# A change to a kernel

A Trainium2 kernel in raw Bass. Each change is traced through the code before it is run; then its result is given, and at the end why.

## The inputs

From the reference program:

~~~python
D_MODEL = 2048
BATCH = 1
SEQ = 256
DEPTH = 1
HEAD_DIM = 128
N_MIX_HEADS = D_MODEL // HEAD_DIM
NSA_HEADS = N_MIX_HEADS // 2
NSA_KV_GROUPS = 2
NSA_HPG = NSA_HEADS // NSA_KV_GROUPS
NSA_CMP_STRIDE = 16
NSA_CMP_LEN = 2 * NSA_CMP_STRIDE
NSA_SEL_BLOCK = 64
NSA_TOPN = 16
NSA_WINDOW = 512
NSA_FORCE_BONUS = 1.0e4
MOBA_HEADS = N_MIX_HEADS - NSA_HEADS
MOBA_BLOCK = 256
MOBA_TOPK = 3
Q_BLK = 64
MEM_LEN = 256
XA_HEADS = 4
XA_DIM = 128
PEER_HEADS = 8
PEER_NKEYS = 128
PEER_NEXPERTS = PEER_NKEYS * PEER_NKEYS
PEER_QDIM = 256
PEER_TOPK = 16
PEER_TOK_BLK = 128
DN_ALPHA = (2 * DEPTH) ** 0.25
DN_BETA = (8 * DEPTH) ** -0.25
LN_EPS = 1e-5
NSA_Q_COLS = NSA_HEADS * HEAD_DIM
NSA_KV_COLS = NSA_KV_GROUPS * HEAD_DIM
NSA_GATE_COLS = NSA_HEADS * 3
MOBA_COLS = MOBA_HEADS * HEAD_DIM
IN_SPLITS = [NSA_Q_COLS] + [NSA_KV_COLS] * 6 + [NSA_GATE_COLS] + [MOBA_COLS] * 3
IN_COLS = sum(IN_SPLITS)
kernel_name = 'nsa_moba_peer_deepnorm_hybrid'
def setup_inputs(seed: int = 0) -> dict:
    key = jax.random.key(seed)
    ks = jax.random.split(key, 24)
    nrm = lambda k, shape, s: jax.random.normal(k, shape, jnp.float32) * s
    L = DEPTH
    return {
        'x': nrm(ks[0], (BATCH, SEQ, D_MODEL), 1.0),
        'mem': nrm(ks[1], (BATCH, MEM_LEN, D_MODEL), 1.0),
        'w_in': nrm(ks[2], (L, D_MODEL, IN_COLS), D_MODEL ** -0.5),
        'cmp_pe_k': nrm(ks[3], (L, NSA_CMP_LEN, HEAD_DIM), 0.1),
        'cmp_w1_k': nrm(ks[4], (L, NSA_CMP_LEN, HEAD_DIM, HEAD_DIM), (NSA_CMP_LEN * HEAD_DIM) ** -0.5),
        'cmp_w2_k': nrm(ks[5], (L, HEAD_DIM, HEAD_DIM), HEAD_DIM ** -0.5),
        'cmp_pe_v': nrm(ks[6], (L, NSA_CMP_LEN, HEAD_DIM), 0.1),
        'cmp_w1_v': nrm(ks[7], (L, NSA_CMP_LEN, HEAD_DIM, HEAD_DIM), (NSA_CMP_LEN * HEAD_DIM) ** -0.5),
        'cmp_w2_v': nrm(ks[8], (L, HEAD_DIM, HEAD_DIM), HEAD_DIM ** -0.5),
        'w_out': nrm(ks[9], (L, NSA_Q_COLS + MOBA_COLS, D_MODEL), DN_BETA * (NSA_Q_COLS + MOBA_COLS) ** -0.5),
        'ln1_g': 1.0 + nrm(ks[10], (L, D_MODEL), 0.01),
        'ln1_b': nrm(ks[11], (L, D_MODEL), 0.01),
        'xa_wq': nrm(ks[12], (L, D_MODEL, XA_HEADS * XA_DIM), D_MODEL ** -0.5),
        'xa_wkv': nrm(ks[13], (L, D_MODEL, 2 * XA_HEADS * XA_DIM), D_MODEL ** -0.5),
        'xa_wo': nrm(ks[14], (L, XA_HEADS * XA_DIM, D_MODEL), DN_BETA * (XA_HEADS * XA_DIM) ** -0.5),
        'ln2_g': 1.0 + nrm(ks[15], (L, D_MODEL), 0.01),
        'ln2_b': nrm(ks[16], (L, D_MODEL), 0.01),
        'peer_wq': nrm(ks[17], (L, D_MODEL, PEER_HEADS * PEER_QDIM), D_MODEL ** -0.5),
        'peer_subkeys': nrm(ks[18], (L, PEER_HEADS, 2, PEER_NKEYS, PEER_QDIM // 2), (PEER_QDIM // 2) ** -0.5),
        'peer_u': nrm(ks[19], (L, PEER_NEXPERTS, D_MODEL), D_MODEL ** -0.5),
        'peer_v': nrm(ks[20], (L, PEER_NEXPERTS, D_MODEL), DN_BETA),
        'ln3_g': 1.0 + nrm(ks[21], (L, D_MODEL), 0.01),
        'ln3_b': nrm(ks[22], (L, D_MODEL), 0.01),
    }
def setup_inputs(seed=0):
    import zlib
    import numpy as np
    out = dict(_drawn_inputs(seed))
    spreads = {}
    factors = {'cmp_pe_k': 7.832, 'ln3_g': 5.529, 'ln3_b': 5.651}
    for name, (base, spread) in spreads.items():
        noise = np.random.default_rng([zlib.crc32(name.encode()), seed]).standard_normal(out[name].shape)
        drawn = base * np.exp(spread * noise) if base else spread * noise
        out[name] = __import__('jax').numpy.asarray(drawn.astype(out[name].dtype))
    for name, factor in factors.items():
        out[name] = (out[name] * factor).astype(out[name].dtype)
    return out
~~~

## The kernel

This version passes the check below. Parts that the changes do not touch are left out, as marked.

~~~python
from contextlib import ExitStack
import concourse.bass as bass
from concourse import mybir
F32 = mybir.dt.float32
F32R = mybir.dt.float32r
U32 = mybir.dt.uint32
ALU = mybir.AluOpType
ACT = mybir.ActivationFunctionType
AX_X = mybir.AxisListType.X
P = 128
T = 256
TT = T // P
D = 2048
KO = D // P
NQ = D // 512
HD = 128
NSA_H, MOBA_H, GROUPS = 8, 8, 2
CMP_STRIDE, CMP_LEN = 16, 32
N_CMP = T // CMP_STRIDE - 1
XA_H = 4
PEER_H, NKEYS, TOPK = 8, 128, 16
SCALE = float(HD) ** -0.5
ALPHA = 2.0 ** 0.25
EPS = 1e-5
MASKED = -1.0e30
TAKEN = -3.0e38
SLOPES = [2.0 ** (-(i + 1) / 2.0) for i in range(16)]
S_KC = 0
S_W1K = 8
S_NQ = 10
S_W1V = 18
S_GATE = 20
S_V = 21
S_MQK = 33
S_WOUT = 49
S_XK = 65
S_XV = 69
S_XQ = 73
S_XO = 77
S_PQ = 81
EARLY_G = 5
S_U0 = 97
S_V0 = S_U0 + 8 * EARLY_G
S_PEER = S_V0 + 8 * EARLY_G
GROUPS_P = 16
LATE_G = GROUPS_P - EARLY_G
PER_G = 16
N_SLOTS = S_PEER + LATE_G * PER_G
N_EARLY = 8 * EARLY_G
R = 4
AHEAD = R - 1
RP = 8
RV = 4
RH = 3
RL = 5
U_SPLIT = 8
PER_S = U_SPLIT + 8
ND = 192
NS = T - ND
PAIRS = PEER_H * TOPK
GATHERS = PAIRS * NS // P
BUFS = 3
N_NQ, N_GATE, N_MQK, N_XK, N_XQ, N_PQ, N_U = 8, 16, 17, 33, 37, 41, 57
B_KS, B_KW, B_NQ, B_MQ = 0, 2, 4, 12
A_X = 4
A_MIX = A_X + 4
A_MEM = A_MIX + 4
A_H1 = A_MEM + 8
A_XO = A_H1 + XA_H
A_H2 = A_XO + 8
PLAIN = (S_W1K, S_W1K + 1, S_W1V, S_W1V + 1)
UNITS = 24
DEEP = 3
QUAD = 4
STAGE_T = 16
SQ = STAGE_T // QUAD
N_STAGE = ND // STAGE_T
QUADS = ND // QUAD
WHILE_LOADING = 4
CHOICE_S = 8 * EARLY_G - QUADS // 4 - WHILE_LOADING
GELU_G = 7
GELU_I = 7
H2_AT = 31
V_FIRST = 5
IN_EXP, IN_CHOICE = 3, 4
IN_G, IN_LOADING, IN_V0, IN_LATE = 15, 2, 20, 9
IN_LATE_U = 3
class Steps:
    def __init__(self, eng, sem):
        self.eng, self.sem, self.n = eng, sem, 0
    def done(self, ins):
        ins.then_inc(self.sem, 1)
        self.n += 1
    def settle(self):
        self.eng.wait_ge(self.sem, self.n)
def build(nc, a):
    with ExitStack() as ctx:
        def sb(name, shape, dt=F32, c=ctx):
            return c.enter_context(nc.sbuf_tensor(name, shape, dt))
        def sem(name):
            return ctx.enter_context(nc.semaphore(name))
        bank = [ctx.enter_context(nc.psum_tensor(f"bank{i}", [P, 512], F32)) for i in range(8)]
        with ExitStack() as c0:
            ring_raw = sb("ring_raw", [P, R, 2048], c=c0)
            ring_hi = sb("ring_hi", [P, R, 2048], F32R, c0)
            ring_lo = sb("ring_lo", [P, R, 2048], F32R, c0)
            act_split = sb("act_split", [P, KO, 2, T], F32R, c0)
# ... lines 108 to 114 left out
        early = sb("early", [P, 32, T])
        rows = sb("rows", [P, BUFS, D])
        hrow = sb("hrow", [P, D])
        ident = sb("ident", [P, P])
# ... lines 119 to 123 left out
        with ExitStack() as c0:
            CW = T + 16
# ... lines 126 to 172 left out
        with ExitStack() as c2:
            pq = sb("pq", [P, 16, T], c=c2)
        with ExitStack() as c2:
            stage = sb("stage", [P, 2, P, STAGE_T], c=c2)
        split_b = sb("split_b", [P, 2, 2048], F32R)
        with ExitStack() as c2:
            accC = sb("accC", [P, D], c=c2)
        h2T = sb("h2T", [P, KO, ND])
        idxT = sb("idxT", [P, 3, T])
        iota_row = sb("iota_row", [P, P])
        eidx = sb("eidx", [P, GATHERS], U32)
        gpair = sb("gpair", [P, GATHERS])
        apair = sb("apair", [P, GATHERS])
        wpair = sb("wpair", [P, GATHERS])
        fold = sb("fold", [P, NS + P])
        with ExitStack() as c3:
            sv = sb("sv", [P, 16, TOPK], c=c3)
            si = sb("si", [P, 16, TOPK], U32, c3)
            sif = sb("sif", [P, 16, TOPK], F32, c3)
            tv = sb("tv", [P, TT, PEER_H, TOPK], c=c3)
            tj = sb("tj", [P, PEER_H, TOPK], U32, c3)
            tji = sb("tji", [P, 2, PEER_H, TOPK], U32, c3)
            tjf = sb("tjf", [P, 2, PEER_H, TOPK], F32, c3)
            pick = sb("pick", [P, TT, 3, PEER_H, TOPK], c=c3)
            eixf = sb("eixf", [P, PAIRS], c=c3)
            eix = sb("eix", [P, PAIRS], U32, c3)
            gsum = sb("gsum", [P, TT, PEER_H], c=c3)
            subk = sb("subk", [P, 16, P], c=c3)
            sc = sb("sc", [P, 16, P], c=c3)
        with ExitStack() as c3:
            oh1 = sb("oh1", [P, 2, QUAD, P], c=c3)
            oh2 = sb("oh2", [P, 2, QUAD, P], c=c3)
        with ExitStack() as c3:
            w_split = sb("w_split", [P, 8, 2 * ND + NS], F32R, c3)
            wt = sb("wt", [P, 2, ND], c=c3)
            gbuf = sb("gbuf", [P, 2, N_STAGE, 8, STAGE_T], F32, c3)
            ga = sb("ga", [P, 2, ND], c=c3)
        actT_hi, actT_lo = act_split[:, :, 0, :], act_split[:, :, 1, :]
        SQUARES = [P, PEER_H, TOPK, TOPK]
        def early_chunk(k):
            flat = early[:].rearrange("p c t -> p (c t)")
            return flat[:, k * ND:(k + 1) * ND]
        def raw_slot(n):
            if n < N_EARLY:
                return experts[:, n % RP, :], x_part[n % RP], n // RP + 1
            if n < 2 * N_EARLY:
                m = n - N_EARLY
                return experts[:, m % RV, :], x_part[m % RV], N_EARLY // RP + m // RV + 1
            k = n - 2 * N_EARLY
            if k % RL < RV:
                return experts[:, k % RL, :], x_part[k % RL], N_EARLY // RP + N_EARLY // RV + k // RL + 1
            return late_raw[:], late_part, k // RL + 1
        def split_slot(m):
            if m < N_EARLY:
                return N_EARLY + m
            g, i = (m - N_EARLY) // PER_S, (m - N_EARLY) % PER_S
            return 2 * N_EARLY + PER_G * g + (i if i < U_SPLIT else i + 8 - U_SPLIT)
        def split_u(g, i):
            return N_EARLY + PER_S * (g - EARLY_G) + i
        def split_v(g, i):
            return N_EARLY + PER_S * (g - EARLY_G) + U_SPLIT + i
        def plain_u(g, i):
            return N_EARLY + (8 - U_SPLIT) * (g - EARLY_G) + i - U_SPLIT
        def split(m):
            slot = split_b[:] if m % RH == 0 else split_a[:, m % RH - 1]
            return slot[:, 0, :], slot[:, 1, :]
        cand = pq[:, 0:8, :].rearrange("p h (i j) -> p h i j", i=TOPK)
        hot = pq[:, 8:16, :].rearrange("p h (i j) -> p h i j", i=TOPK)
        landed = [sem(f"landed{r}") for r in range(R)]
        first_landed = [[sem(f"first_landed{r}{q}") for q in range(3)] + [landed[r]] for r in range(2)]
        first_hi = sem("first_hi")
        first_lo = sem("first_lo")
        hi_ready = sem("hi_ready")
        lo_ready = sem("lo_ready")
        slots_done = sem("slots_done")
        tb_out = sem("tb_out")
        block_half = sem("block_half")
        blocks_ready = sem("blocks_ready")
        gate_psum = sem("gate_psum")
        act_nb = sem("act_nb")
        dve_nb = sem("dve_nb")
        x_landed = [sem(f"x_landed{i}") for i in range(4)]
        const_landed = sem("const_landed")
        mem_landed = sem("mem_landed")
        res_landed = sem("res_landed")
        gb_landed = sem("gb_landed")
        subk_landed = sem("subk_landed")
        act_hi = sem("act_hi")
# ... lines 261 to 344 left out
        gdram = nc.dram_tensor("gate_matrix", (P, N_STAGE, P, STAGE_T), F32, kind="Internal").ap()
# ... lines 346 to 390 left out
        def _(pool):
# ... lines 392 to 399 left out
            st.done(pool.affine_select(out=ident[:], in_=ident[:], compare_op=ALU.not_equal, fill=1.0, base=0,
                                       pattern=[[-1, P]], channel_multiplier=1))
            st.done(pool.affine_select(out=dist[:, 0:P], in_=dist[:, 0:P], compare_op=ALU.is_ge, fill=MASKED, base=0,
                                       pattern=[[-1, P]], channel_multiplier=1))
            st.done(pool.affine_select(out=dist[:, P:384], in_=dist[:, P:384], compare_op=ALU.is_ge, fill=MASKED, base=P,
                                       pattern=[[-1, T]], channel_multiplier=1))
            for ap, fill in ((distc, MASKED), (maskc, 0.0)):
                st.done(pool.affine_select(out=ap[:], in_=ap[:], compare_op=ALU.is_ge, fill=fill, base=-(CMP_LEN - 1),
                                           pattern=[[P, TT], [0, NSA_H], [-CMP_STRIDE, 16]], channel_multiplier=1))
            st.settle()
            for h in range(NSA_H):
                pool.tensor_scalar(distc[:, :, h, :], distc[:, :, h, :], SLOPES[2 * h], None, ALU.mult).then_inc(consts, 1)
            pool.wait_ge(act_lo, A_X)
            pool.dma_start(pe_raw[:], a["peT"]).then_inc(const_landed, 16)
            pool.dma_start(w2[:], a["w2"]).then_inc(const_landed, 16)
            for u in range(UNITS):
                pool.wait_ge(r_ready, u + 1)
                for t, (c0, c1) in enumerate(((0, P), (P, 384))):
                    pool.tensor_scalar(z[:, u % DEEP, c0:c1], z[:, u % DEEP, c0:c1], rr[:, u % DEEP, t:t + 1], None,
                                       ALU.mult).then_inc(p_ready, 1)
            pool.wait_ge(act_lo, A_MIX)
            pool.dma_start(hres[:], a["x"]).then_inc(res_landed, 16)
            pool.dma_start(mem_raw[:], a["memT"]).then_inc(mem_landed, 16)
            for k in range(2):
                if k:
                    pool.wait_ge(ln_ready, 8)
                for j, name in enumerate((f"ln{k + 1}_g", f"ln{k + 1}_b")):
                    pool.dma_start(gb[:, j, :], a[name].partition_broadcast(P)).then_inc(gb_landed, 16)
            pool.wait_ge(ln_ready, 16)
            pool.wait_ge(slots_done, S_PQ + 1)
            pool.dma_start(subk[:], a["subkT"]).then_inc(subk_landed, 16)
            pool.iota(iota_row[:], [[1, P]], base=0, channel_multiplier=0, allow_small_or_imprecise_dtypes=True).then_inc(consts, 1)
            pool.wait_ge(slots_done, S_U0)
            for half in range(2):
                pool.dma_start(hrow[half * NS:(half + 1) * NS, :], hres[NS:P, 1, :]).then_inc(hrow_landed, 16)
            pool.wait_ge(eix_ready, 1)
            for half in range(2):
                pool.dma_start(eidx[half * NS:(half + 1) * NS, :],
                               eix[NS:P, half * GATHERS:(half + 1) * GATHERS]).then_inc(eidx_landed, 16)
            pool.wait_ge(eidx_landed, 32)
            for n in range(2 * GATHERS):
                if n >= BUFS:
                    pool.wait_ge(row_used, n - BUFS + 1)
                if n == 2 * BUFS:
                    pool.wait_ge(pick_ready, TT)
                    for half in range(2):
                        pool.dma_start(gpair[half * NS:(half + 1) * NS, :],
                                       pick[NS:P, 1, 2].rearrange("p h k -> p (h k)")[:, half * GATHERS:(half + 1) * GATHERS]
                                       ).then_inc(gpair_landed, 16)
                table, k = (a["peer_u"], n) if n < GATHERS else (a["peer_v"], n - GATHERS)
                pool.indirect_dma_start(rows[:, n % BUFS, :], None, table,
                                        bass.IndirectOffsetOnAxis(ap=eidx[:, k:k + 1], axis=0)).then_inc(row_landed[n % BUFS], 16)
            pool.wait_ge(row_used, 2 * GATHERS)
            for j, name in enumerate(("ln3_g", "ln3_b")):
                pool.dma_start(gb3[:, j, :], a[name].partition_broadcast(P)).then_inc(gb_landed, 16)
        @block.tensor
        def _(pe):
            PASSES = ((0, 0), (0, 1), (1, 0))
            ring = (ring_hi, ring_lo)
            act = (actT_hi, actT_lo)
            def block_slot(s, n, lap=None, fresh=None, tiles=(0, KO), compressed=None):
                if tiles[0] == 0 and s > 1:
                    pe.wait_ge(lo_ready, s + 1 if lap is None else lap + (s + 1))
                for k in range(*tiles):
                    if compressed is not None:
# ... lines 465 to 494 left out
            def pair(m):
                return bank[2 + 2 * (m % 2)], bank[3 + 2 * (m % 2)]
# ... lines 497 to 502 left out
            def compress(kv, l):
                half, j = l // 16, l % 16
                s = (S_W1K, S_W1V)[kv] + half
                if l == 0:
                    pe.wait_ge(blocks_ready, kv + 1)
                if j == 0:
                    pe.wait_ge(landed[s % R], 16 * (s // R + 1))
                last = pe.matmul(bank[6 + kv][:, 0:32], ring_raw[:, s % R, j * P:(j + 1) * P], blocks[:, l, :],
                                 start=(l == 0), stop=(l == CMP_LEN - 1))
                if j == 15:
                    last.then_inc(slots_done, 1)
# ... lines 514 to 553 left out
            def scores(u):
                qb, kb, _, _ = units[u]
                out = bank[4 + u % 2]
                pe.matmul(out[:, 0:P], qkT[:, qb, 0:P], qkT[:, kb, 0:P], start=True, stop=True)
                pe.matmul(out[:, P:384], qkT[:, qb, P:T], qkT[:, kb, :], start=True, stop=True).then_inc(s_ready, 1)
            def turn(u):
                pe.wait_ge(p_ready, 2 * (u + 1))
                if u >= 2:
                    pe.wait_ge(pt_out, u - 1)
                for i in range(3):
                    last = pe.transpose(bank[6 + u % 2][:, i * P:(i + 1) * P], z[:, u % DEEP, i * P:(i + 1) * P], ident[:])
                last.then_inc(pt_done, 1)
# ... lines 566 to 581 left out
            def moba_blocks(upto):
                nonlocal done
                while done < min(upto, 2 * MOBA_H):
                    pe.wait_ge(tb_out, N_MQK + done - 1)
                    block_slot(S_MQK + done, N_MQK + done)
                    done += 1
# ... lines 588 to 616 left out
            def turn_residual(kq, banks, ready):
                pe.wait_ge(ln_ready, ready)
                for t in range(TT):
                    for i in range(4):
                        k = 4 * kq + i
                        last = pe.transpose(bank[banks[t]][:, i * P:(i + 1) * P], hres[:, t, k * P:(k + 1) * P], ident[:])
                    last.then_inc(ht_done, 1)
# ... lines 624 to 630 left out
            def turn_weights(h):
                pe.wait_ge(xp_ready, 2 * (h + 1))
                if h >= 2:
                    pe.wait_ge(xt_out, h - 1)
                for kb in range(2):
                    for t in range(TT):
                        c = kb * T + t * P
                        last = pe.transpose(bank[6 + h % 2][:, c:c + P], xp[:, h, t * T + kb * P:t * T + kb * P + P], ident[:])
                last.then_inc(xt_done, 1)
            def cross_scores(h):
                pe.wait_ge(tb_out, N_XQ + h + 1)
                for t in range(TT):
                    last = pe.matmul(bank[2 + h][:, t * T:(t + 1) * T], xq[:, h, t * P:(t + 1) * P], xk[:, h, :],
                                     start=True, stop=True)
                last.then_inc(xs_ready, 1)
# ... lines 646 to 696 left out
            def early_slot(k, tiles=(0, KO)):
                if tiles[0] == 0:
                    pe.wait_ge(tb_out, N_U + k - 1)
                    pe.wait_ge(x_part[k % RP], 16 * (k // RP + 1))
                for ko in range(*tiles):
                    last = pe.matmul(bank[(N_U + k) % 2][:, 0:ND], experts[:, k % RP, ko * P:(ko + 1) * P], h2T[:, ko, :],
                                     start=(ko == 0), stop=(ko == KO - 1))
                if tiles[1] == KO:
                    last.then_inc(u_done, 1)
# ... lines 706 to 725 left out
            def split_products(c, hi, lo, whole, j, first, final, fresh=False):
                rest = bank[C_BANK + j]
                pe.matmul(whole[:, :], w_split[:, c, 0:P], hi, start=first, stop=False, skip_group_check=True)
                pe.matmul(whole[:, :], w_split[:, c, ND:ND + P], hi, start=False, stop=False, skip_group_check=True)
                pe.matmul(rest[:, :], w_split[:, c, ND + P:ND + 2 * P], hi, start=fresh, stop=False, skip_group_check=True)
                pe.matmul(whole[:, :], w_split[:, c, 0:P], lo, start=False, stop=final, skip_group_check=True)
                return pe.matmul(rest[0:ND - P, :], w_split[:, c, P:ND], lo, start=False, stop=final, skip_group_check=True)
            def rest_products(c, hi, lo, j):
                rest = bank[C_BANK + j]
                pe.matmul(rest[:, :], w_split[:, c, ND + P:ND + 2 * P], hi, start=False, stop=False, skip_group_check=True)
                return pe.matmul(rest[0:ND - P, :], w_split[:, c, P:ND], lo, start=False, stop=(c == 7), skip_group_check=True)
            def whole_products(c, hi, lo, whole, first, final):
                pe.matmul(whole[:, :], w_split[:, c, 0:P], hi, start=first, stop=False, skip_group_check=True)
                pe.matmul(whole[:, :], w_split[:, c, ND:ND + P], hi, start=False, stop=False, skip_group_check=True)
                return pe.matmul(whole[:, :], w_split[:, c, 0:P], lo, start=False, stop=final, skip_group_check=True)
# ... lines 741 to 756 left out
            def folded(j):
                pe.wait_ge(c_out, j + 1)
                if j >= 2:
                    pe.wait_ge(dve_nb, 16 + j - 1)
                cols = slice(j * 512, (j + 1) * 512)
                pe.matmul(bank[j % 2][:, :], fold[:, NS:NS + P], hrow[:, cols], start=True, stop=False)
                pe.matmul(bank[j % 2][:, :], fold[:, 0:P], accC[:, cols], start=False, stop=True).then_inc(back_ready, 1)
            def bank_free(g, i):
                if i < U_SPLIT:
                    pe.wait_ge(sum_out, U_SPLIT * (g - EARLY_G) + i + 1)
                else:
                    pe.wait_ge(tb_out, N_U + plain_u(g, i) + 1)
            for g in range(EARLY_G, GROUPS_P):
# ... lines 770 to 797 left out
                for j in range(NQ):
                    pe.wait_ge(v_out, 4 + max(0, NQ * (g - EARLY_G) + j - 1))
                    if g == GROUPS_P - 1 and j == NQ - 1:
                        break
# ... lines 802 to 833 left out
            def high(s, lap=None):
                r, laps = s % R, 16 * (s // R + 1)
                act.wait_ge(landed[r], laps if lap is None else lap * (16 // R) + laps)
                if s == S_PQ:
                    act.copy(pq_first[:, 0], ring_raw[:, r, :]).then_inc(hi_ready, 1)
                    return
                if lap is not None:
                    act.wait_ge(slots_done, lap + (s - AHEAD))
                elif s >= R:
                    act.wait_ge(slots_done, s - AHEAD)
                n = 1 if s in PLAIN else 2048
                act.copy(ring_hi[:, r, 0:n], ring_raw[:, r, 0:n]).then_inc(hi_ready, 1)
            def deviation(n, t=slice(0, TT)):
                act.wait_ge(var_ready, n)
                act.activation(rstd[:, t], rstd[:, t], ACT.Sqrt).then_inc(rstd_ready, 1)
            def rows_out(s, m, dst):
                act.wait_ge(slots_done, s + 1)
                for t in range(TT):
                    act.copy(dst(t), bank[2 + 2 * (m % 2) + t][:, :]).then_inc(act_nb, 1)
            def block_cross(s, n, scale=None):
                act.wait_ge(slots_done, s + 1)
                if n >= 2:
                    act.wait_ge(tb_out, n - 1)
                if scale is None:
                    ins = act.copy(bcross[:, n % 2, :], bank[n % 2][:, T:2 * T])
                else:
                    ins = act.mul(bcross[:, n % 2, :], bank[n % 2][:, T:2 * T], scale)
                ins.then_inc(block_half, 1)
# ... lines 862 to 876 left out
            def hidden(kv):
                act.wait_ge(slots_done, (S_W1K, S_W1V)[kv] + 2)
                act.activation(hidT[:, kv, :], bank[6 + kv][:, 0:32], ACT.Gelu_apprx_tanh).then_inc(hid_ready, 1)
# ... lines 880 to 911 left out
            def exponentials(u):
                act.wait_ge(nm_ready, u + 1)
                for t, (c0, c1) in enumerate(((0, P), (P, 384))):
                    act.activation(z[:, u % DEEP, c0:c1], z[:, u % DEEP, c0:c1], ACT.Exp, bias=nm[:, u % DEEP, t:t + 1],
                                   accum_out=rs[:, u % DEEP, t:t + 1]).then_inc(e_done, 1)
            def turned_out(u):
                act.wait_ge(pt_done, u + 1)
                if u >= 2:
                    act.wait_ge(pv_done, u - 1)
                act.copy(pT[:, u % 2, :], bank[6 + u % 2][:, 0:384]).then_inc(pt_out, 1)
            def out_of_bank(u):
                h, i, kind = units[u][2], u // 3, u % 3
                if kind:
                    act.wait_ge(pv_done, u + 1)
                    act.copy(heads[:, h, :], bank[3 if kind == 2 else 2][:, 0:T]).then_inc(head_out, 1)
            done = 0
            def moba_blocks(upto):
                nonlocal done
                while done < min(upto, 2 * MOBA_H):
                    high(S_MQK + done + AHEAD)
                    block_cross(S_MQK + done, N_MQK + done, SCALE if done % 2 == 0 else None)
                    done += 1
# ... lines 934 to 968 left out
            def residual_high(kq, first):
                for t in range(TT):
                    act.wait_ge(ht_done, first + 2 * kq + t + 1)
                    act.copy(actT_hi[:, 4 * kq:4 * kq + 4, t * P:(t + 1) * P],
                             bank[HT_BANKS[kq % 2][t]][:].rearrange("p (k t) -> p k t", k=4)).then_inc(act_hi, 1)
# ... lines 974 to 978 left out
            def cross_exp(h):
                act.wait_ge(xm_ready, h + 1)
                for t in range(TT):
                    act.activation(xp[:, h, t * T:(t + 1) * T], bank[2 + h][:, t * T:(t + 1) * T], ACT.Exp,
                                   bias=xm[:, h, t:t + 1], scale=SCALE, accum_out=xr[:, h, t:t + 1]).then_inc(xe_done, 1)
# ... lines 984 to 988 left out
            def weights_out(h):
                act.wait_ge(xt_done, h + 1)
                if h >= 2:
                    act.wait_ge(xo_done, h - 1)
                act.copy(xpT[:, h % 2, :], bank[6 + h % 2][:, :]).then_inc(xt_out, 1)
# ... lines 994 to 1007 left out
            def turned_high(t, q):
                n = (P, ND - P)[t]
                act.wait_ge(ht_done, 8 + 4 * t + q + 1)
                turned = bank[XO_BANKS[t][q]][:].rearrange("p (k t) -> p k t", k=4)
                act.copy(actT_hi[:, 4 * q:4 * q + 4, t * P:(t + 1) * P], turned).then_inc(act_hi, 1)
                act.copy(h2T[:, 4 * q:4 * q + 4, t * P:t * P + n], turned[:, :, 0:n]).then_inc(h2_ready, 1)
# ... lines 1014 to 1028 left out
            def early_activation(k):
                act.wait_ge(u_done, k + 1)
                act.activation(early_chunk(k), bank[(N_U + k) % 2][:, 0:ND], ACT.Gelu_apprx_tanh).then_inc(tb_out, 1)
# ... lines 1032 to 1055 left out
            def load_gates(q):
                if q >= 2:
                    act.wait_ge(wt_ready, 8 * (q - 1))
                act.dma_start(gbuf[:, q % 2], gdram[:, :, 8 * q:8 * q + 8, :]).then_inc(g_landed[q % 2], 16)
            def split_high(m):
                tile, landing, count = raw_slot(split_slot(m))
                act.wait_ge(landing, 16 * count)
                if m >= RH:
                    act.wait_ge(split_used, m - RH + 1)
                elif m:
                    act.wait_ge(u_done, N_EARLY - 4 + 2 * m)
                act.copy(split(m)[0], tile).then_inc(split_hi, 1)
            def w_high(c):
                act.wait_ge(wt_ready, c + 1)
                if c >= 8:
                    act.wait_ge(split_used, c - 7 if c < N_EARLY else split_u(c // 8, 0))
                act.copy(w_split[:, c % 8, 2 * ND:2 * ND + NS], wt[:, c % 2, P:ND])
                act.copy(w_split[:, c % 8, 0:ND], wt[:, c % 2, :]).then_inc(w_hi, 1)
                if c % 8 == 7 and c // 8 + 2 < GROUPS_P:
                    load_gates(c // 8 + 2)
# ... lines 1076 to 1124 left out
        def _(dve):
            st = Steps(dve, dve_step)
            def low(s, lap=None):
                r = s % R
                dve.wait_ge(hi_ready, s + 1 if lap is None else lap + (s + 1))
                if s == S_PQ:
                    part((pq_first[:, 0], pq_first[:, 1]), ring_raw[:, r, :]).then_inc(lo_ready, 1)
                    return
                n = 1 if s in PLAIN else 2048
                dve.tensor_tensor(ring_lo[:, r, 0:n], ring_raw[:, r, 0:n], ring_hi[:, r, 0:n].bitcast(F32),
                                  ALU.subtract).then_inc(lo_ready, 1)
            def block_sum(n, dst, scale=1.0):
                dve.wait_ge(block_half, n + 1)
                dve.scalar_tensor_tensor(out=dst, in0=bank[n % 2][:, 0:T], scalar=scale, in1=bcross[:, n % 2, :], op0=ALU.mult,
                                         op1=ALU.add).then_inc(tb_out, 1)
            def part(ap, src):
                return dve.tensor_tensor(ap[1], src, ap[0].bitcast(F32), ALU.subtract)
# ... lines 1142 to 1159 left out
            def blocks_sum(kv):
                dve.wait_ge(const_landed, 32)
                for g in range(GROUPS):
                    src = cmpT[:, 2 * kv + g, 0:CW]
                    windows = bass.AP(src.tensor, src.offset, [src.ap[0], [1, CMP_LEN], [CMP_STRIDE, 16]])
                    ins = dve.tensor_tensor(blocks[:, :, 16 * g:16 * g + 16], windows,
                                            pe_raw[:, kv, :].unsqueeze(2).broadcast_to([P, CMP_LEN, 16]), ALU.add)
                    st.done(ins)
                st.settle()
                dve.sem_inc(blocks_ready, 1)
# ... lines 1170 to 1208 left out
            st.settle()
            dve.tensor_tensor(thn(zc), thn(zc), wide(mc), ALU.subtract).then_inc(zc_ready, 1)
            low(S_V + 5 + AHEAD)
            dve.wait_ge(ec_ready, 1)
# ... lines 1213 to 1228 left out
            def biased(u):
                h = units[u][2]
                slope = SLOPES[2 * h] if h < NSA_H else SLOPES[2 * (h - NSA_H) + 1]
                dve.wait_ge(s_ready, u + 1)
                if u >= DEEP:
                    dve.wait_ge(pt_done, u - DEEP + 1)
                dve.scalar_tensor_tensor(out=z[:, u % DEEP, :], in0=dist[:], scalar=slope, in1=bank[4 + u % 2][:, 0:384],
                                         op0=ALU.mult, op1=ALU.add).then_inc(z_done, 1)
                dve.wait_ge(z_done, u + 1)
                for t, (c0, c1) in enumerate(((0, P), (P, 384))):
                    ins = dve.tensor_reduce(nm[:, u % DEEP, t:t + 1], z[:, u % DEEP, c0:c1], AX_X, ALU.max, negate=True)
                ins.then_inc(nm_ready, 1)
            def normed(u):
                h = units[u][2]
                dve.wait_ge(e_done, 2 * (u + 1))
                if u >= DEEP:
                    dve.wait_ge(p_ready, 2 * (u - DEEP + 1))
                ins = dve.reciprocal(rr[:, u % DEEP, :], rs[:, u % DEEP, :])
                if h < NSA_H:
                    st.done(ins)
                    st.settle()
                    ins = dve.tensor_tensor(rr[:, u % DEEP, :], rr[:, u % DEEP, :], gates[:, :, h, 1 + u % 3], ALU.mult)
                ins.then_inc(r_ready, 1)
            done = 0
            def moba_blocks(upto):
                nonlocal done
                while done < min(upto, 2 * MOBA_H):
                    low(S_MQK + done + AHEAD)
                    block_sum(N_MQK + done, qkT[:, B_MQ + done, :], SCALE if done % 2 == 0 else 1.0)
                    done += 1
# ... lines 1259 to 1268 left out
            def add_rows(s, bank0, j, scale, nb, stat):
                for t in range(TT):
                    h = hres[:, t, j * 512:(j + 1) * 512]
                    dve.scalar_tensor_tensor(out=h, in0=h, scalar=scale, in1=bank[bank0 + t][:, :], op0=ALU.mult,
                                             op1=ALU.add).then_inc(dve_nb, 1)
                if stat:
                    dve.wait_ge(dve_nb, nb)
                    for t in range(TT):
                        st.done(dve.bn_stats(stats[:, t, j, :], hres[:, t, j * 512:(j + 1) * 512]))
            def norm(gains, n, meanwhile=()):
# ... lines 1279 to 1290 left out
                for j in range(NQ + 1):
# ... lines 1292 to 1299 left out
                    if j:
                        c = slice((j - 1) * 512, j * 512)
                        dve.wait_ge(dve_step, marked)
                        for t in range(TT):
                            dve.scalar_tensor_tensor(out=hres[:, t, c], in0=hres[:, t, c], scalar=rstd[:, t:t + 1],
                                                     in1=gains[:, 1, c], op0=ALU.mult, op1=ALU.add).then_inc(ln_ready, 1)
                    if spare and j in (0, 2):
                        spare.pop(0)()
            def add_folded(j):
                h = hres[:, 1, j * 512:(j + 1) * 512]
                dve.wait_ge(back_ready, j + 1)
                dve.scalar_tensor_tensor(out=h, in0=h, scalar=ALPHA, in1=bank[j % 2][:, :], op0=ALU.mult,
                                         op1=ALU.add).then_inc(dve_nb, 1)
                dve.wait_ge(dve_nb, 16 + j + 1)
                st.done(dve.bn_stats(stats[:, 1, j, :], h))
            def residual_low(kq, hi_first):
                for t in range(TT):
                    dve.wait_ge(act_hi, hi_first + 2 * kq + t + 1)
                    sl = (slice(None), slice(4 * kq, 4 * kq + 4), slice(t * P, (t + 1) * P))
                    part((actT_hi[sl], actT_lo[sl]),
                         bank[HT_BANKS[kq % 2][t]][:].rearrange("p (k t) -> p k t", k=4)).then_inc(act_lo, 1)
# ... lines 1321 to 1335 left out
            def second_block():
                block_sum(N_XK + 1, xk[:, 1, :])
                low(S_XK + 1 + AHEAD)
# ... lines 1339 to 1348 left out
            def cross_max(h):
                dve.wait_ge(xs_ready, h + 1)
                st.done(dve.tensor_reduce(xm[:, h, :], bank[2 + h][:].rearrange("p (t k) -> p t k", t=TT), AX_X, ALU.max))
                st.settle()
                dve.tensor_scalar(xm[:, h, :], xm[:, h, :], -SCALE, None, ALU.mult).then_inc(xm_ready, 1)
            for b in range(XA_H):
                low(S_XQ + b + AHEAD)
# ... lines 1356 to 1358 left out
            def cross_norm(h):
                dve.wait_ge(xe_done, 2 * (h + 1))
                st.done(dve.reciprocal(xr[:, h, :], xr[:, h, :]))
                st.settle()
                for t in range(TT):
                    dve.tensor_scalar(xp[:, h, t * T:(t + 1) * T], xp[:, h, t * T:(t + 1) * T], xr[:, h, t:t + 1], None,
                                      ALU.mult).then_inc(xp_ready, 1)
            cross_norm(0)
            cross_max(2)
# ... lines 1368 to 1374 left out
            def add_half(t, j):
                dve.wait_ge(slots_done if t else xo_first, S_XO + j + 1 if t else j + 1)
                h = hres[:, t, j * 512:(j + 1) * 512]
                dve.scalar_tensor_tensor(out=h, in0=h, scalar=ALPHA, in1=bank[XO_BANKS[t][j]][:, :], op0=ALU.mult,
                                         op1=ALU.add).then_inc(dve_nb, 1)
                dve.wait_ge(dve_nb, 8 + 4 * t + j + 1)
                st.done(dve.bn_stats(stats[:, t, j, :], h))
            def half_variance(t):
                st.settle()
                st.done(dve.bn_aggr(mv2[:, t, :], stats[:, t].rearrange("p j c -> p (j c)")))
                st.settle()
                st.done(dve.tensor_scalar(rstd[:, t:t + 1], mv2[:, t, 1:2], EPS, None, ALU.add))
                st.settle()
                dve.reciprocal(rstd[:, t:t + 1], rstd[:, t:t + 1]).then_inc(var_ready, 1)
            def centred(t, j, gains):
                h = hres[:, t, j * 512:(j + 1) * 512]
                st.done(dve.scalar_tensor_tensor(out=h, in0=h, scalar=mv2[:, t, 0:1], in1=gains[:, 0, j * 512:(j + 1) * 512],
                                                 op0=ALU.subtract, op1=ALU.mult))
                return st.n
            def scaled(t, j, gains, mark, turn):
                h = hres[:, t, j * 512:(j + 1) * 512]
                dve.wait_ge(dve_step, mark)
                dve.wait_ge(rstd_ready, turn)
                dve.scalar_tensor_tensor(out=h, in0=h, scalar=rstd[:, t:t + 1], in1=gains[:, 1, j * 512:(j + 1) * 512],
                                         op0=ALU.mult, op1=ALU.add).then_inc(ln_ready, 1)
            def half_low(t, q):
                dve.wait_ge(act_hi, A_XO + 4 * t + q + 1)
                dve.wait_ge(h2_ready, 4 * t + q + 1)
                sl = (slice(None), slice(4 * q, 4 * q + 4), slice(t * P, (t + 1) * P))
                part((actT_hi[sl], actT_lo[sl]),
                     bank[XO_BANKS[t][q]][:].rearrange("p (k t) -> p k t", k=4)).then_inc(act_lo, 1)
# ... lines 1406 to 1438 left out
            for b in range(16):
                block_sum(N_PQ + b, pq[:, b, :])
                if b + R < 16:
                    low(S_PQ + b + R)
            def best16(n, values, top, index):
                for b in range(n):
                    st.done(dve.max(top(b, 0), values(b)))
                st.settle()
                for b in range(n):
                    st.done(dve.max_index(index(b, 0), top(b, 0), values(b)))
                for b in range(n):
                    st.done(dve.match_replace(values(b), top(b, 0), values(b), TAKEN))
                st.settle()
                for b in range(n):
                    st.done(dve.max(top(b, 1), values(b)))
                st.settle()
                for b in range(n):
                    st.done(dve.max_index(index(b, 1), top(b, 1), values(b)))
                st.settle()
            def gathered(n):
                b, k = n % BUFS, n % GATHERS
                if n == 0:
                    dve.wait_ge(hrow_landed, 32)
                if n == GATHERS:
                    dve.wait_ge(wpair_gelu, 1)
                    dve.wait_ge(gpair_landed, 32)
                    dve.tensor_tensor(wpair[:], wpair[:], gpair[:], ALU.mult).then_inc(wpair_ready, 1)
                    dve.wait_ge(wpair_ready, 1)
                    dve.wait_ge(row_used, GATHERS)
                dve.wait_ge(row_landed[b], 16 * (n // BUFS + 1))
                if n < GATHERS:
                    ins = dve.scalar_tensor_tensor(out=rows[:, b, :], in0=rows[:, b, :], scalar=1.0, in1=hrow[:], op0=ALU.mult,
                                                   op1=ALU.mult, accum_out=apair[:, k:k + 1])
                elif n == GATHERS:
                    ins = dve.tensor_scalar(hrow[:], rows[:, b, :], wpair[:, k:k + 1], None, ALU.mult)
                else:
                    dve.wait_ge(row_used, n)
                    ins = dve.scalar_tensor_tensor(out=hrow[:], in0=rows[:, b, :], scalar=wpair[:, k:k + 1], in1=hrow[:],
                                                   op0=ALU.mult, op1=ALU.add)
                ins.then_inc(row_used, 1)
            seen = 0
            def gathers(upto):
                nonlocal seen
                while seen < min(upto, 2 * GATHERS):
                    gathered(seen)
                    seen += 1
            for t in (1, 0):
                dve.wait_ge(key_psum, 2)
                dve.wait_ge(key_out, 4)
                best16(16, lambda b: bank[4 + b // 4][:, (b % 4) * P:(b % 4 + 1) * P] if t else sc[:, b, :],
                       lambda b, i: sv[:, b, 8 * i:8 * i + 8], lambda b, i: si[:, b, 8 * i:8 * i + 8])
                st.done(dve.tensor_copy(sif[:], si[:]))
                halves = sv[:].rearrange("p (h c) k -> p h c k", c=2)
                st.done(dve.tensor_tensor(cand, halves[:, :, 0, :].unsqueeze(3).broadcast_to(SQUARES),
                                          halves[:, :, 1, :].unsqueeze(2).broadcast_to(SQUARES), ALU.add))
                st.settle()
                pairs = lambda h: cand[:, h].rearrange("p i j -> p (i j)")
                best16(PEER_H, pairs,
                       lambda h, i: tv[:, t, h, 8 * i:8 * i + 8], lambda h, i: tj[:, h, 8 * i:8 * i + 8])
                st.done(dve.tensor_copy(gsum[:, t], tv[:, t, :, 0]))
                st.done(dve.tensor_scalar(tji[:, 0], tj[:], 4, None, ALU.logical_shift_right))
                st.done(dve.tensor_scalar(tji[:, 1], tj[:], TOPK - 1, None, ALU.bitwise_and))
                st.settle()
                st.done(dve.tensor_copy(tjf[:], tji[:]))
                spread = lambda ap: ap.unsqueeze(2).broadcast_to([P, PEER_H, TOPK])
                dve.tensor_tensor(tv[:, t], tv[:, t], spread(gsum[:, t]), ALU.subtract).then_inc(tv_ready, 1)
                st.settle()
                indices = sif[:].rearrange("p (h c) k -> p h c k", c=2)
                count = iota_row[:, 0:TOPK].unsqueeze(1).unsqueeze(1).broadcast_to(SQUARES)
                dve.wait_ge(consts, NSA_H + 1)
                for c in range(2):
                    st.done(dve.tensor_tensor(hot, tjf[:, c].unsqueeze(3).broadcast_to(SQUARES), count, ALU.is_equal))
                    st.settle()
                    st.done(dve.tensor_tensor(hot, hot, indices[:, :, c, :].unsqueeze(2).broadcast_to(SQUARES), ALU.mult))
                    st.settle()
                    st.done(dve.tensor_reduce(pick[:, t, c].rearrange("p h k -> p (h k)"),
                                              hot.rearrange("p h i j -> p (h i) j"), AX_X, ALU.add))
                    st.settle()
                if t == 1:
                    flat = lambda c: pick[:, 1, c].rearrange("p h k -> p (h k)")
                    st.done(dve.scalar_tensor_tensor(out=eixf[:], in0=flat(0), scalar=float(NKEYS), in1=flat(1), op0=ALU.mult,
                                                     op1=ALU.add))
                    st.settle()
                    dve.tensor_copy(eix[:], eixf[:]).then_inc(eix_ready, 1)
            gathers(IN_EXP)
            dve.wait_ge(te_done, TT)
            for t in range(TT):
                st.done(dve.tensor_reduce(gsum[:, t], pick[:, t, 2], AX_X, ALU.add))
            st.settle()
            st.done(dve.reciprocal(gsum[:], gsum[:]))
            st.settle()
            for t in range(TT):
                dve.tensor_tensor(pick[:, t, 2], pick[:, t, 2], spread(gsum[:, t]), ALU.mult).then_inc(pick_ready, 1)
            st.done(dve.memset(fold[:, NS:P], 0.0))
            for c in (0, P):
                st.done(dve.tensor_tensor(fold[:, c:c + NS], ident[:, 0:NS], ident[:, NS:P], ALU.add))
            gathers(IN_CHOICE)
            dve.wait_ge(idx_out, 2)
            for n in range(QUADS):
                if n >= 2:
                    dve.wait_ge(g_mm, n - 1)
                for j in range(QUAD):
                    tok = n * QUAD + j
                    ins = dve.tensor_scalar(oh1[:, n % 2, j, :], iota_row[:], idxT[:, 0, tok:tok + 1], idxT[:, 2, tok:tok + 1],
                                            ALU.is_equal, ALU.mult)
                ins.then_inc(oh1_ready, 1)
                dve.tensor_tensor(oh2[:, n % 2], iota_row[:].unsqueeze(1).broadcast_to([P, QUAD, P]),
                                  idxT[:, 1, n * QUAD:(n + 1) * QUAD].unsqueeze(2).broadcast_to([P, QUAD, P]),
                                  ALU.is_equal).then_inc(oh2_ready, 1)
                gathers(IN_CHOICE + (IN_G - IN_CHOICE) * (n + 1) // QUADS)
            def split_low(m):
                hi, lo = split(m)
                dve.wait_ge(split_hi, m + 1)
                dve.tensor_tensor(lo, raw_slot(split_slot(m))[0], hi.bitcast(F32), ALU.subtract).then_inc(split_lo, 1)
            def gated(src, c):
                if c % 8 == 0:
                    dve.wait_ge(g_landed[c // 8 % 2], 16 * (c // 16 + 1))
                if c >= 2:
                    dve.wait_ge(w_ready, c - 1)
                staged = lambda ap: ap.rearrange("p (s t) -> p s t", s=N_STAGE)
                dve.tensor_tensor(staged(wt[:, c % 2, :]), staged(src), gbuf[:, c // 8 % 2, :, c % 8, :],
                                  ALU.mult).then_inc(wt_ready, 1)
            def w_low(c):
                dve.wait_ge(w_hi, c + 1)
                w, whole = w_split[:, c % 8, :], wt[:, c % 2, :]
                dve.tensor_tensor(w[:, ND:2 * ND], whole, w[:, 0:ND].bitcast(F32), ALU.subtract).then_inc(w_ready, 1)
            def gather_experts(g, j):
                cols = slice(j * 512, (j + 1) * 512)
                dve.wait_ge(split_used, split_v(g, 2 * j + 1) + 1)
                dve.wait_ge(v_out, 4 + max(0, NQ * (g - EARLY_G - 1) + j + 1))
                dve.tensor_tensor(hres[:, 0, cols], hres[:, 0, cols], bank[2 + j % 2][:, :], ALU.add).then_inc(v_out, 1)
            def last_norm(t, turn):
                dve.wait_ge(gb_landed, 96)
                marks = [centred(t, j, gb3) for j in range(2)]
                for j in range(NQ):
                    scaled(t, j, gb3, marks[j], turn)
                    if j + 2 < NQ:
                        marks.append(centred(t, j + 2, gb3))
            gathers(IN_G + IN_LOADING // 2)
            split_low(0)
            gathers(IN_G + IN_LOADING)
# ... lines 1580 to 1600 left out
            for n, j in enumerate(V0_LAST):
# ... lines 1602 to 1606 left out
                dve.scalar_tensor_tensor(out=h, in0=h, scalar=ALPHA, in1=bank[V0_BANKS[j]][:, :], op0=ALU.mult,
                                         op1=ALU.add).then_inc(v_out, 1)
                if n == 1:
                    split_low(N_EARLY + 1)
            split_low(N_EARLY + 2)
            for g in range(EARLY_G, GROUPS_P):
                before = IN_G + IN_LOADING + IN_V0 + IN_LATE * (g - EARLY_G)
                last_group = g == GROUPS_P - 1
                for i in range(8):
                    c = 8 * g + i
                    dve.wait_ge(cross_out, U_SPLIT * (g - EARLY_G) + i + 1)
                    dve.tensor_tensor(ga[:, i % 2, :], ga[:, i % 2, :], bank[(N_U + i) % 2][:, 0:ND],
                                      ALU.add).then_inc(sum_out, 1)
                    if i:
                        dve.wait_ge(ga_ready, U_SPLIT * (g - EARLY_G) + i)
# ... lines 1622 to 1650 left out
HT_BANKS = ((6, 7), (2, 3))
HEAD_QUARTERS = (0, 2, 1, 3)
XO_BANKS = ((2, 3, 4, 5), (1, 0, 6, 7))
HALF_LOW = (4, 5, 7, 8)
# ... lines 1655 to 1657 left out
C_BANK = 4
def causal_units():
    units = []
    for h in range(NSA_H):
        g = h // (NSA_H // GROUPS)
        units.append((B_NQ + h, B_KS + g, h, g * HD))
        units.append((B_NQ + h, B_KW + g, h, 256 + g * HD))
        units.append((B_MQ + 2 * h, B_MQ + 2 * h + 1, NSA_H + h, 512 + h * HD))
    return units
# ... lines 1667 to 1669 left out
    def columns(w):
        n = w.shape[1] // P
        return w.reshape(KO, P, n, P).transpose(2, 1, 0, 3).reshape(n, P, KO * P)
    def rows(w):
        q, n = w.shape[0] // 512, w.shape[1] // 512
        return w.reshape(q, 4, P, n, 512).transpose(3, 0, 2, 1, 4).reshape(n * q, P, 2048)
# ... lines 1676 to 1714 left out
def kernel(**inputs):
    import concourse.bacc as bacc
    from concourse.bass_utils import run_bass_kernel_spmd
    nc = bacc.Bacc("TRN2", target_bir_lowering=False, num_devices=1)
    arrays = lay_out(inputs)
    aps = {n: nc.dram_tensor(f"in_{n}", v.shape, F32, kind="ExternalInput").ap() for n, v in arrays.items()}
    aps["out"] = nc.dram_tensor("out", (T, D), F32, kind="ExternalOutput").ap()
    build(nc, aps)
    r = run_bass_kernel_spmd(nc, [{f"in_{n}": v for n, v in arrays.items()}], core_ids=[0])
    return r.results[0]["out"].reshape(1, T, D)
~~~

## The check

Each version is built for the chip and then run in the instruction-level simulator with its race detector on. The run must end, and the outputs must be finite and agree with the reference within bounds. A version can fail by a data race, a semaphore race, a deadlock, NaN or inf, wrong values, a read of memory that it has not written, or a refusal by the build. The simulator fills memory that was never written with NaN and refuses most reads of bytes that still belong to an earlier tile.

## Change 1, to the kernel above

~~~diff
--- before.py
+++ after.py
@@ -58,6 +58,9 @@
 ND = 192
 NS = T - ND
 PAIRS = PEER_H * TOPK
+RUN = 8
+RUNS = TOPK // RUN + RUN
+CANDS = RUNS * RUN
 GATHERS = PAIRS * NS // P
 BUFS = 3
 N_NQ, N_GATE, N_MQK, N_XK, N_XQ, N_PQ, N_U = 8, 16, 17, 33, 37, 41, 57
@@ -82,8 +85,8 @@
 GELU_I = 7
 H2_AT = 31
 V_FIRST = 5
-IN_EXP, IN_CHOICE = 3, 4
-IN_G, IN_LOADING, IN_V0, IN_LATE = 15, 2, 20, 9
+IN_EXP, IN_CHOICE = 9, 10
+IN_G, IN_LOADING, IN_V0, IN_LATE = 21, 2, 20, 8
 IN_LATE_U = 3
 class Steps:
     def __init__(self, eng, sem):
@@ -193,6 +196,7 @@
             tj = sb("tj", [P, PEER_H, TOPK], U32, c3)
             tji = sb("tji", [P, 2, PEER_H, TOPK], U32, c3)
             tjf = sb("tjf", [P, 2, PEER_H, TOPK], F32, c3)
+            tjs = sb("tjs", [P, 2, PEER_H, TOPK], F32, c3)
             pick = sb("pick", [P, TT, 3, PEER_H, TOPK], c=c3)
             eixf = sb("eixf", [P, PAIRS], c=c3)
             eix = sb("eix", [P, PAIRS], U32, c3)
@@ -236,7 +240,7 @@
         def split(m):
             slot = split_b[:] if m % RH == 0 else split_a[:, m % RH - 1]
             return slot[:, 0, :], slot[:, 1, :]
-        cand = pq[:, 0:8, :].rearrange("p h (i j) -> p h i j", i=TOPK)
+        cand = pq[:, 0:8, 0:CANDS].rearrange("p h (r c) -> p h r c", c=RUN)
         hot = pq[:, 8:16, :].rearrange("p h (i j) -> p h i j", i=TOPK)
         landed = [sem(f"landed{r}") for r in range(R)]
         first_landed = [[sem(f"first_landed{r}{q}") for q in range(3)] + [landed[r]] for r in range(2)]
@@ -1489,17 +1493,34 @@
                        lambda b, i: sv[:, b, 8 * i:8 * i + 8], lambda b, i: si[:, b, 8 * i:8 * i + 8])
                 st.done(dve.tensor_copy(sif[:], si[:]))
                 halves = sv[:].rearrange("p (h c) k -> p h c k", c=2)
-                st.done(dve.tensor_tensor(cand, halves[:, :, 0, :].unsqueeze(3).broadcast_to(SQUARES),
-                                          halves[:, :, 1, :].unsqueeze(2).broadcast_to(SQUARES), ALU.add))
-                st.settle()
-                pairs = lambda h: cand[:, h].rearrange("p i j -> p (i j)")
+                fronts, backs = halves[:, :, 0, :], halves[:, :, 1, :]
+                top, most = TOPK // RUN, [P, PEER_H, RUN - 1, RUN]
+                st.done(dve.tensor_tensor(cand[:, :, 0:top, :].rearrange("p h r c -> p h (r c)"), backs,
+                                          fronts[:, :, 0:1].broadcast_to([P, PEER_H, TOPK]), ALU.add))
+                st.done(dve.tensor_tensor(cand[:, :, top:RUNS - 1, :], fronts[:, :, 1:RUN].unsqueeze(3).broadcast_to(most),
+                                          backs[:, :, 0:RUN].unsqueeze(2).broadcast_to(most), ALU.add))
+                st.done(dve.tensor_tensor(cand[:, :, RUNS - 1, :], fronts[:, :, RUN:TOPK],
+                                          backs[:, :, 0:1].broadcast_to([P, PEER_H, RUN]), ALU.add))
+                st.settle()
+                pairs = lambda h: cand[:, h].rearrange("p r c -> p (r c)")
                 best16(PEER_H, pairs,
                        lambda h, i: tv[:, t, h, 8 * i:8 * i + 8], lambda h, i: tj[:, h, 8 * i:8 * i + 8])
                 st.done(dve.tensor_copy(gsum[:, t], tv[:, t, :, 0]))
-                st.done(dve.tensor_scalar(tji[:, 0], tj[:], 4, None, ALU.logical_shift_right))
-                st.done(dve.tensor_scalar(tji[:, 1], tj[:], TOPK - 1, None, ALU.bitwise_and))
-                st.settle()
-                st.done(dve.tensor_copy(tjf[:], tji[:]))
+                st.done(dve.tensor_scalar(tji[:, 0], tj[:], 3, None, ALU.logical_shift_right))
+                st.done(dve.tensor_scalar(tji[:, 1], tj[:], RUN - 1, None, ALU.bitwise_and))
+                st.settle()
+                st.done(dve.tensor_copy(tjs[:], tji[:]))
+                st.settle()
+                run, col, rank = tjs[:, 0], tjs[:, 1], tjf
+                st.done(dve.scalar_tensor_tensor(out=rank[:, 0], in0=run, scalar=float(RUNS - 1), in1=col, op0=ALU.is_ge,
+                                                 op1=ALU.mult))
+                st.done(dve.tensor_scalar(rank[:, 1], run, 1.0, float(RUN), ALU.is_equal, ALU.mult))
+                st.settle()
+                st.done(dve.tensor_tensor(col, col, rank[:, 0], ALU.subtract))
+                st.done(dve.tensor_scalar(run, run, 1.0, 0.0, ALU.subtract, ALU.max))
+                st.settle()
+                st.done(dve.tensor_tensor(rank[:, 0], rank[:, 0], run, ALU.add))
+                st.done(dve.tensor_tensor(rank[:, 1], rank[:, 1], col, ALU.add))
                 spread = lambda ap: ap.unsqueeze(2).broadcast_to([P, PEER_H, TOPK])
                 dve.tensor_tensor(tv[:, t], tv[:, t], spread(gsum[:, t]), ALU.subtract).then_inc(tv_ready, 1)
                 st.settle()
~~~

### Trace

1. The diff, hunk by hunk.
 - Constants: `RUN = 8`, `RUNS = 16 // 8 + 8 = 10`, `CANDS = 80`.
 - Schedule: `IN_EXP` 3 to 9, `IN_CHOICE` 4 to 10, `IN_G` 15 to 21, `IN_LATE` 9 to 8. These steer the vector queue's `gathers(upto)`, which touches `rows`, `row_landed`, `row_used`, `apair`.
 - New SBUF tensor `tjs`, [P, 2, 8, 16] F32.
 - `cand` becomes `pq[:, 0:8, 0:CANDS]` seen as [P, 8, 10, 8]; `hot` is untouched.
 - The choice code: three adds build 80 candidates per head; `pairs` spans 80 columns; the decoding of `tj` into `tjf` goes through `tjs` and new arithmetic.

2. Space. `tjs` takes 2*8*16*4 = 1024 bytes per partition. The whole total cannot be formed, because allocations are left out; the growth is small.

3. Do 80 candidates hold the top 16 of the 256 sums? With both halves sorted descending, pair (i, j) is beaten by or tied with (i+1)(j+1)-1 others, so only (i+1)(j+1) <= 16 matters. Row i=0 needs j up to 15: runs 0 and 1 hold all 16. Row i=1 needs j up to 7: run 2 holds 8. Rows 2 to 7 need at most 5: runs 3 to 8 hold 8 each. Rows 8 to 15 need j=0 only: run 9 holds them. The set is sufficient.

4. Are the three adds of legal shape, and is every candidate written? `cand[:, :, 0:2, :]` has steps 8 and 1, so `(r c)` merges to 16 contiguous columns; `backs` is [P, 8, 16] and `fronts[:, :, 0:1]` broadcasts to it. `cand[:, :, 2:9, :]` is [P, 8, 7, 8], matching `most`. `cand[:, :, 9, :]` is [P, 8, 8], as is `fronts[:, :, 8:16]`. Runs 0-1, 2-8 and 9 cover all 80 columns, and `st.settle()` precedes `best16`. All operands are fp32 in SBUF on the vector engine, with as many dimensions as `SQUARES` had. No unwritten column is read.

5. Is the decoding right? The flat index is 8*run + col, so shift by 3 and mask by 7 fit.
 - Run 0, col 5: `rank[:, 0]` = 0, `rank[:, 1]` = 0; run becomes max(-1, 0) = 0; result (0, 5).
 - Run 1, col 5: `rank[:, 1]` = 8; run becomes 0; result (0, 13).
 - Run 4, col 3: run becomes 3; result (3, 3).
 - Run 9, col 6: `rank[:, 0]` = 6, col becomes 0, run becomes 8; result (14, 0).
 All four match the layout of step 4.

6. Is the decoding ordered? The Trainium skill's page on the vector engine warns that its DRAIN does not make a same-engine read after write safe. Here `tjs` is copied, then `st.settle()`; `rank` is written, then settled; `col` and `run` are rewritten in place, then settled; the last two adds to `rank` are `st.done`, and the `st.settle()` after the `tv` subtraction covers them before `hot` reads `tjf`. In the second trip (t=0), the first trip's readers of `tjf` were settled inside the `for c in range(2)` loop. Every dependent pair has a wait between.

7. The schedule constants. `GATHERS` = 128*64/128 = 64, so there are 128 gathers. At the tail, 21 + 2 + 20 + 8*11 = 131, at least 128, so every gather can still be consumed under the printed formula; exactly how the late calls use it is partly left out.

8. Does the early call fit what the Pool queue can supply? The vector queue, after the t loop, runs `gathers(IN_EXP)`, now 9, with `seen` = 0. It consumes n = 0 to 8, each with `dve.wait_ge(row_landed[b], 16 * (n // BUFS + 1))`. Only after this call come `dve.wait_ge(te_done, TT)` and the multiplication carrying `.then_inc(pick_ready, 1)`.
 On the Pool queue, the loop over n waits `row_used >= n - 2` from n = 3, and then has `if n == 2 * BUFS:` with `pool.wait_ge(pick_ready, TT)`. With `BUFS = 3`, that is n = 6, ahead of the `indirect_dma_start` for n = 6.

9. By hand. Pool issues n = 0, 1, 2 into slots 0, 1, 2. The vector queue consumes 0 and `row_used` = 1, so Pool issues n = 3; likewise 4 and 5 once `row_used` reaches 2 and 3. The vector queue consumes 3, 4, 5, reaching `row_used` = 6. `row_landed[0]` stands at 32 (n = 0 and n = 3).
 At n = 6 Pool passes `row_used >= 4` and stops at `pick_ready >= 2`. The vector queue at `gathered(6)` has b = 0 and waits for `row_landed[0] >= 48`. The third increment of 16 on that semaphore belongs to gather 6, which Pool has not issued. `pick_ready` can rise only by the two multiplications later in the same vector queue.

10. Can either wait be met otherwise? Each engine runs its own instruction stream in order, so the vector queue cannot pass its wait to reach the `pick_ready` increments, nor Pool its own to reach gather 6. The printed increments of `pick_ready` are those two alone, and `row_landed` is incremented only by the gather DMAs. In the old version `gathers(3)` needed only n = 0 to 2, and `gathers(IN_CHOICE)` came after the `pick_ready` increments, so the cycle was absent. The diff changes no Pool line, and neither the condition `n == 2 * BUFS` nor `BUFS` moves. The largest early count that could proceed is 6; 9 exceeds it.

11. Weighing. The candidate set, its decoding and its ordering hold. The raised `IN_EXP` makes the vector queue consume gathers 6 to 8 before publishing `pick_ready`, while Pool holds gather 6 until `pick_ready` reaches 2. This cycle depends on no timing and no left-out line seems able to break it. No race or wrong value is met earlier in the traced code. The forecast is a deadlock, with the vector queue stuck at `row_landed[0] >= 48` and Pool at `pick_ready >= 2`.

Verdict before the run: it deadlocks (chance of passing: 3 in 100).

### Result

The version deadlocked.

~~~text
DeadlockException: Deadlock detected!
simulate(): machine quiescent with 36 timeline(s) still parked — deadlock:
  core 0 I-12622: parked on SemWait { wait: SyncWait { sync_type: semaphore, id: 178, ant_name: Some("idx_psum"), wait_mode: sem_ge_imm, wait_value: Some(1), wait_reg: None }, receive_overhead_ns: 8 }
  core 0 I-15631: parked on SemWait { wait: SyncWait { sync_type: semaphore, id: 218, ant_name: Some("row_landed0"), wait_mode: sem_ge_imm, wait_value: Some(48), wait_reg: None }, receive_overhead_ns: 7 }
[cut]
~~~

## Trying a fix

Steps 8 to 10 found it: `row_landed0` at 48 is the vector queue's wait in `gathered(6)`, set off by `IN_EXP` 9; Pool likely holds gather 6 at `pick_ready`, though the list is cut. Pool's stop must follow the early gathers; moving it keeps the new schedule.

~~~diff
--- before.py
+++ after.py
@@ -445,5 +445,5 @@
                 if n >= BUFS:
                     pool.wait_ge(row_used, n - BUFS + 1)
-                if n == 2 * BUFS:
+                if n == IN_EXP:
                     pool.wait_ge(pick_ready, TT)
                     for half in range(2):
~~~

Pool now issues gathers 0 to 8 before its `pick_ready` wait, so `gathers(9)` finishes and both `pick_ready` increments follow. The `gpair` copies go out before gather 9, which `gathers(IN_CHOICE)` consumes, far ahead of n = 64. No space changes. The main risk is the late schedule: n = 64 can now fall inside group 7, where `wpair_gelu` depends on left-out lines and could hide a second deadlock. Chance of passing: 77 in 100.

The patched version deadlocked.

~~~text
DeadlockException: Deadlock detected!
simulate(): machine quiescent with 14 timeline(s) still parked — deadlock:
  Core 0: DVE waits for PE, PE waits for DVE.
  Core 0: DVE is stuck at I-17638 (TensorScalarPtr, kernel.py:1315): back_ready (Sem224) is 0 and must be >= 1. PE I-11686 (Matmult, kernel.py:767) would add 1, but comes 2 instructions after I-11684, where PE is stuck; 3 more instructions would add to it.
  Core 0: PE is stuck at I-11684 (EventSemaphore, just before kernel.py:766): row_used (Sem221) is 127 and
~~~

### A second try, on top of the first

The first fault is gone: 127 gathers were consumed, and a second fault that it hid now shows. The vector queue sits in `add_folded(0)` waiting for `back_ready` 1. PE, before the first `folded` matmul, waits on `row_used`, which stands at 127; the message is cut there, but 2 * `GATHERS` = 128 is the likely bound. For the last group `before` is 21 + 2 + 20 + 8 * 10 = 123, against 15 + 2 + 20 + 9 * 10 = 127 in the old version, so `IN_LATE` 8 sets it off. The left-out calls likely asked for four more, which was enough only from 127. Step 7 counted a whole `IN_LATE` for that group. A repair must consume gather 127 ahead of `add_folded`'s wait; draining there leaves every earlier quota unchanged.

~~~diff
--- before.py
+++ after.py
@@ -1311,4 +1311,5 @@
                         spare.pop(0)()
             def add_folded(j):
+                gathers(2 * GATHERS)
                 h = hres[:, 1, j * 512:(j + 1) * 512]
                 dve.wait_ge(back_ready, j + 1)
~~~

`gathers` stops at 128, so the new call consumes exactly gather 127 before `add_folded(0)` waits, and nothing on later calls. Pool can issue that gather at `row_used` 125. PE's wait then passes with `hrow` complete, and Pool's last `row_used` wait is met too. Nothing before the tail moves and no space is added. What remains is an error hidden behind the tail, or wrong values in the new decoding, which the trace found sound. Chance of passing: 88 in 100.

The patched version passed the check.

The pass confirms that both stalls are gone with the 80 candidates and the new quotas kept; the patched version was not run on a chip. The patch cures the second fault. "enough only from 127" is false: four more suffice from 124. Those four are a guess at left-out calls, and PE's wait on `row_used` stands in left-out lines too.

## Why change 1 failed

Each engine runs its own instruction stream and meets the others through semaphores, as the Trainium skill's overview states; so a queue must not consume an item that its producer holds back for a signal which the consumer gives later. Before the change, `IN_EXP` = 3 and the `pick_ready` increments ahead of `gathers(IN_CHOICE)` protected these lines.

The second rule is the same for an ending: every unit that a final wait counts must be consumed before its consumer blocks on what follows that wait. The old quotas started the last group high enough.

On a chip. A chip would hang too, by that rule (not run).

The trace in hindsight. Steps 8 and 9 decided it. The message shows the vector queue's half; Pool's half is cut from it, and the first patch bears that half out, since it moves only Pool's stop and the stall is gone. Pool's own ring wait at n = 6 needs 4, and the largest early count that can proceed is 6, as step 10 says. The 80 candidates and the four decoded examples also recount.

Step 7 has the sum 131 right but its conclusion, that every gather can still be consumed, did not hold: the first patched run stopped one gather short. The step said that the late calls are partly left out, and a sum of quotas does not show where in the last group they are used.

In step 4 "as many dimensions as `SQUARES` had" is loose, since `SQUARES` has four and the first and third adds have three. The failing result shows the stall, not the values; the patched version keeps the new candidate code and passes, which supports steps 3 to 6.

To carry over. When a constant moves how far one queue consumes a ring before it publishes a semaphore, find the producer's wait on that semaphore and check that every item consumed earlier is issued before that wait. Then check that the last items are consumed before their consumer blocks on what follows the final wait that counts them, not merely that the quotas add up.
